# The last feed-forward block's down projection and output store moved to token-major layout, with the gate row and residual turned in advance

A Trainium2 kernel in Tile, reviewed for correctness before it was run.

## The reference

~~~python
import jax
import jax.numpy as jnp
from jax import lax
import numpy as np
D_MODEL = 1024
BATCH = 1
SEQ = 256
DEPTH = 2
GRID_W = 64
CTX_LEN = 256
N_MOD = 9
D_FF = 2816
RMS_EPS = 1e-6
NEG_INF = -1e30
GLA_HEADS = 4
GLA_DK = 128
GLA_DV = 256
GLA_LR = 16
GLA_TAU = 16.0
GLA_CHUNK = 64
NAT_HEADS = 16
NAT_HD = 64
WIN_R = 8
WIN_C = 16
GQA_HEADS = 8
GQA_KV_HEADS = 2
GQA_HD = 128
Q_BLOCK = 128
ROPE_BASE = 10000.0
N_BRANCH = 3
BRANCH_W = GLA_HEADS * GLA_DV
IN_SPLITS = (
    GLA_HEADS * GLA_DK,
    GLA_HEADS * GLA_DK,
    GLA_HEADS * GLA_DV,
    GLA_HEADS * GLA_DV,
    2 * GLA_LR,
    NAT_HEADS * NAT_HD,
    NAT_HEADS * NAT_HD,
    NAT_HEADS * NAT_HD,
    GQA_HEADS * GQA_HD,
    GQA_KV_HEADS * GQA_HD,
    GQA_KV_HEADS * GQA_HD,
    D_MODEL, D_MODEL, D_MODEL,
)
IN_WIDTH = sum(IN_SPLITS)
kernel_name = 'hybrid_gla_natten_gqa_macaron_dit'
def rms_norm(x, g):
    xf = x.astype(jnp.float32)
    y = xf * lax.rsqrt(jnp.mean(xf * xf, axis=-1, keepdims=True) + RMS_EPS)
    return (y * g.astype(jnp.float32)).astype(x.dtype)
def modulate(h, shift, scale):
    return h * (1.0 + scale) + shift
def swiglu(h, w_up, w_down):
    a, b = jnp.split(h @ w_up, 2, axis=-1)
    return (jax.nn.silu(a) * b) @ w_down
def to_heads(t, n):
    b, l, _ = t.shape
    return t.reshape(b, l, n, -1).transpose(0, 2, 1, 3)
def merge_heads(t):
    b, n, l, d = t.shape
    return t.transpose(0, 2, 1, 3).reshape(b, l, n * d)
def flip(t):
    return jnp.flip(t, axis=2)
def rope_1d(x, pos):
    half = x.shape[-1] // 2
    freqs = ROPE_BASE ** (-jnp.arange(half, dtype=jnp.float32) / half)
    ang = pos.astype(jnp.float32)[:, None] * freqs
    cos, sin = jnp.cos(ang), jnp.sin(ang)
    xf = x.astype(jnp.float32)
    x1, x2 = xf[..., :half], xf[..., half:]
    return jnp.concatenate([x1 * cos - x2 * sin, x2 * cos + x1 * sin], axis=-1).astype(x.dtype)
def rope_2d(x, rows, cols):
    half = x.shape[-1] // 2
    return jnp.concatenate([rope_1d(x[..., :half], rows), rope_1d(x[..., half:], cols)], axis=-1)
def grouped_attention(q, k, v):
    b, h, l, d = q.shape
    kvh = k.shape[1]
    nb = l // Q_BLOCK
    qb = jnp.moveaxis(q.reshape(b, kvh, h // kvh, nb, Q_BLOCK, d), 3, 0)
    def block(qi):
        s = jnp.einsum('bkgqd,bksd->bkgqs', qi, k).astype(jnp.float32)
        p = jax.nn.softmax(s, axis=-1).astype(v.dtype)
        return jnp.einsum('bkgqs,bksd->bkgqd', p, v)
    o = lax.map(block, qb)
    return jnp.moveaxis(o, 0, 3).reshape(b, h, l, d)
def neighbourhood_attention(q, k, v, k_ctx, v_ctx, rpb):
    b, n, l, d = q.shape
    rows = l // GRID_W
    kr = min(WIN_R, rows)
    qg = q.reshape(b, n, rows, GRID_W, d)
    kg = k.reshape(b, n, rows, GRID_W, d)
    vg = v.reshape(b, n, rows, GRID_W, d)
    col = jnp.arange(GRID_W)
    c_start = jnp.clip(col - WIN_C // 2, 0, GRID_W - WIN_C)
    col_mask = (col[None, :] >= c_start[:, None]) & (col[None, :] < c_start[:, None] + WIN_C)
    dc = jnp.clip(col[None, :] - col[:, None] + WIN_C - 1, 0, 2 * WIN_C - 2)
    rpb_c = rpb.astype(jnp.float32)[:, :, dc]
    def row_block(r):
        r_start = jnp.clip(r - kr // 2, 0, rows - kr)
        k_s = lax.dynamic_slice_in_dim(kg, r_start, kr, axis=2)
        v_s = lax.dynamic_slice_in_dim(vg, r_start, kr, axis=2)
        q_r = lax.dynamic_index_in_dim(qg, r, axis=2, keepdims=False)
        dr = r_start + jnp.arange(kr) - r + WIN_R - 1
        bias = rpb_c[:, dr].transpose(0, 2, 1, 3)
        s = jnp.einsum('bhqd,bhikd->bhqik', q_r, k_s).astype(jnp.float32) + bias
        s = jnp.where(col_mask[:, None, :], s, NEG_INF).reshape(b, n, GRID_W, kr * GRID_W)
        s_ctx = jnp.einsum('bhqd,bhcd->bhqc', q_r, k_ctx).astype(jnp.float32)
        p = jax.nn.softmax(jnp.concatenate([s, s_ctx], axis=-1), axis=-1).astype(v.dtype)
        p_lat = p[..., :kr * GRID_W].reshape(b, n, GRID_W, kr, GRID_W)
        return (jnp.einsum('bhqik,bhikd->bhqd', p_lat, v_s)
                + jnp.einsum('bhqc,bhcd->bhqd', p[..., kr * GRID_W:], v_ctx))
    o = lax.map(row_block, jnp.arange(rows))
    return jnp.moveaxis(o, 0, 2).reshape(b, n, l, d)
def gla_chunk_scan(q, k, v, log_a, s0):
    b, n, l, _ = q.shape
    dv = v.shape[-1]
    nc = l // GLA_CHUNK
    def chunks(t):
        return t.astype(jnp.float32).reshape(b, n, nc, GLA_CHUNK, t.shape[-1])
    qc, kc, vc = chunks(q), chunks(k), chunks(v)
    g = jnp.cumsum(chunks(log_a), axis=3)
    g_last = g[:, :, :, -1, :]
    q_e = qc * jnp.exp(g)
    k_in = kc * jnp.exp(-g)
    k_end = kc * jnp.exp(g_last[:, :, :, None, :] - g)
    lower = jnp.tril(jnp.ones((GLA_CHUNK, GLA_CHUNK), dtype=bool))
    att = jnp.where(lower, jnp.einsum('bhnid,bhnjd->bhnij', q_e, k_in), 0.0)
    o_intra = jnp.einsum('bhnij,bhnjv->bhniv', att, vc)
    def step(state, inp):
        q_t, k_t, v_t, gl_t = inp
        o_t = jnp.einsum('bhcd,bhdv->bhcv', q_t, state)
        state = jnp.exp(gl_t)[..., None] * state + jnp.einsum('bhcd,bhcv->bhdv', k_t, v_t)
        return state, o_t
    xs = tuple(jnp.moveaxis(t, 2, 0) for t in (q_e, k_end, vc, g_last))
    _, o_inter = lax.scan(step, s0.astype(jnp.float32), xs)
    return (o_intra + jnp.moveaxis(o_inter, 0, 2)).reshape(b, n, l, dv)
def gla_final_state(k, v, log_a):
    g = jnp.cumsum(log_a.astype(jnp.float32), axis=2)
    k_dec = k.astype(jnp.float32) * jnp.exp(g[:, :, -1:, :] - g)
    return jnp.einsum('bhld,bhlv->bhdv', k_dec, v.astype(jnp.float32))
def gla_bidir(q, k, v, la_f, la_b, s_f, s_b):
    o_f = gla_chunk_scan(q, k, v, la_f, s_f)
    o_b = flip(gla_chunk_scan(flip(q), flip(k), flip(v), flip(la_b), s_b))
    return o_f + o_b
def gla_log_decay(fg, w2, b2, direction):
    z = fg[..., direction * GLA_LR:(direction + 1) * GLA_LR] @ w2[direction] + b2[direction]
    return to_heads(jax.nn.log_sigmoid(z.astype(jnp.float32)) / GLA_TAU, GLA_HEADS)
def gla_branch(p, pc, fg_w2, fg_b, gain, need_ctx):
    k = to_heads(p[1], GLA_HEADS)
    v = to_heads(p[2], GLA_HEADS)
    kc = to_heads(pc[1], GLA_HEADS)
    vc = to_heads(pc[2], GLA_HEADS)
    lac_f = gla_log_decay(pc[4], fg_w2, fg_b, 0)
    lac_b = gla_log_decay(pc[4], fg_w2, fg_b, 1)
    s_f = gla_final_state(kc, vc, lac_f)
    s_b = gla_final_state(flip(kc), flip(vc), flip(lac_b))
    q = to_heads(p[0], GLA_HEADS) * GLA_DK ** -0.5
    o = gla_bidir(q, k, v, gla_log_decay(p[4], fg_w2, fg_b, 0), gla_log_decay(p[4], fg_w2, fg_b, 1), s_f, s_b)
    y = merge_heads(rms_norm(o, gain).astype(p[3].dtype)) * jax.nn.silu(p[3])
    if not need_ctx:
        return y, None
    qc = to_heads(pc[0], GLA_HEADS) * GLA_DK ** -0.5
    zero = jnp.zeros_like(s_f)
    oc = gla_bidir(qc, kc, vc, lac_f, lac_b, zero, zero)
    return y, merge_heads(rms_norm(oc, gain).astype(pc[3].dtype)) * jax.nn.silu(pc[3])
def nat_branch(p, pc, q_gain, k_gain, rpb, need_ctx):
    k = rms_norm(to_heads(p[1], NAT_HEADS), k_gain)
    v = to_heads(p[2], NAT_HEADS)
    kc = rms_norm(to_heads(pc[1], NAT_HEADS), k_gain)
    vc = to_heads(pc[2], NAT_HEADS)
    q = rms_norm(to_heads(p[0], NAT_HEADS), q_gain) * NAT_HD ** -0.5
    y = merge_heads(neighbourhood_attention(q, k, v, kc, vc, rpb))
    if not need_ctx:
        return y, None
    qc = rms_norm(to_heads(pc[0], NAT_HEADS), q_gain) * NAT_HD ** -0.5
    return y, merge_heads(grouped_attention(qc, kc, vc))
def gqa_branch(p, pc, q_gain, k_gain, rows, cols, need_ctx):
    k = rope_2d(rms_norm(to_heads(p[1], GQA_KV_HEADS), k_gain), rows, cols)
    v = to_heads(p[2], GQA_KV_HEADS)
    kc = rms_norm(to_heads(pc[1], GQA_KV_HEADS), k_gain)
    vc = to_heads(pc[2], GQA_KV_HEADS)
    q = rope_2d(rms_norm(to_heads(p[0], GQA_HEADS), q_gain), rows, cols) * GQA_HD ** -0.5
    y = merge_heads(grouped_attention(q, jnp.concatenate([kc, k], axis=2), jnp.concatenate([vc, v], axis=2)))
    if not need_ctx:
        return y, None
    qc = rms_norm(to_heads(pc[0], GQA_HEADS), q_gain) * GQA_HD ** -0.5
    return y, merge_heads(grouped_attention(qc, kc, vc))
def token_mixer(u, uc, rows, cols, w_in, gla_fg_w2, gla_fg_b, gla_norm_g, nat_q_norm, nat_k_norm,
                nat_rpb, gqa_q_norm, gqa_k_norm, w_branch, w_out, need_ctx):
    split_at = [int(s) for s in np.cumsum(IN_SPLITS)[:-1]]
    p = jnp.split(u @ w_in, split_at, axis=-1)
    pc = jnp.split(uc @ w_in, split_at, axis=-1)
    outs = (
        gla_branch(p[0:5], pc[0:5], gla_fg_w2, gla_fg_b, gla_norm_g, need_ctx),
        nat_branch(p[5:8], pc[5:8], nat_q_norm, nat_k_norm, nat_rpb, need_ctx),
        gqa_branch(p[8:11], pc[8:11], gqa_q_norm, gqa_k_norm, rows, cols, need_ctx),
    )
    def merge(ys, gates):
        z = jax.nn.sigmoid(gates[0]) * (ys[0] @ w_branch[0])
        for i in range(1, N_BRANCH):
            z = z + jax.nn.sigmoid(gates[i]) * (ys[i] @ w_branch[i])
        return z @ w_out
    y = merge([o[0] for o in outs], p[11:14])
    yc = merge([o[1] for o in outs], pc[11:14]) if need_ctx else None
    return y, yc
def setup_inputs(seed: int = 0) -> dict:
    key = jax.random.key(seed)
    ks = jax.random.split(key, 20)
    f32 = jnp.float32
    def dense(k, shape, fan_in):
        return jax.random.normal(k, shape, f32) * fan_in ** -0.5
    def gain(k, shape):
        return 1.0 + 0.1 * jax.random.normal(k, shape, f32)
    return {
        'x': jax.random.normal(ks[0], (BATCH, SEQ, D_MODEL), f32),
        'c': jax.random.normal(ks[1], (BATCH, D_MODEL), f32),
        'ctx': jax.random.normal(ks[2], (BATCH, CTX_LEN, D_MODEL), f32),
        'c_ctx': jax.random.normal(ks[3], (D_MODEL,), f32),
        'w_mod': dense(ks[4], (DEPTH, D_MODEL, N_MOD * D_MODEL), D_MODEL),
        'b_mod': 0.01 * jax.random.normal(ks[5], (DEPTH, N_MOD * D_MODEL), f32),
        'norm_g': gain(ks[6], (DEPTH, 3, D_MODEL)),
        'ffn_w_in': dense(ks[7], (DEPTH, 2, D_MODEL, 2 * D_FF), D_MODEL),
        'ffn_w_out': dense(ks[8], (DEPTH, 2, D_FF, D_MODEL), D_FF),
        'w_in': dense(ks[9], (DEPTH, D_MODEL, IN_WIDTH), D_MODEL),
        'gla_fg_w2': dense(ks[10], (DEPTH, 2, GLA_LR, GLA_HEADS * GLA_DK), GLA_LR),
        'gla_fg_b': 0.1 * jax.random.normal(ks[11], (DEPTH, 2, GLA_HEADS * GLA_DK), f32),
        'gla_norm_g': gain(ks[12], (DEPTH, GLA_DV)),
        'nat_q_norm': gain(ks[13], (DEPTH, NAT_HD)),
        'nat_k_norm': gain(ks[14], (DEPTH, NAT_HD)),
        'nat_rpb': 0.2 * jax.random.normal(ks[15], (DEPTH, NAT_HEADS, 2 * WIN_R - 1, 2 * WIN_C - 1), f32),
        'gqa_q_norm': gain(ks[16], (DEPTH, GQA_HD)),
        'gqa_k_norm': gain(ks[17], (DEPTH, GQA_HD)),
        'w_branch': dense(ks[18], (DEPTH, N_BRANCH, BRANCH_W, D_MODEL), BRANCH_W),
        'w_out': dense(ks[19], (DEPTH, D_MODEL, D_MODEL), D_MODEL),
    }
def reference(x, c, ctx, c_ctx, w_mod, b_mod, norm_g, ffn_w_in, ffn_w_out, w_in, gla_fg_w2, gla_fg_b,
              gla_norm_g, nat_q_norm, nat_k_norm, nat_rpb, gqa_q_norm, gqa_k_norm, w_branch, w_out):
    n_tok = x.shape[1]
    t = jnp.arange(n_tok, dtype=jnp.int32)
    rows = t // GRID_W
    cols = t % GRID_W
    h = ctx
    s_c = jax.nn.silu(c)
    s_cc = jax.nn.silu(c_ctx)
    for l in range(DEPTH):
        need_ctx = l < DEPTH - 1
        sh1, sc1, g1, sh2, sc2, g2, sh3, sc3, g3 = jnp.split((s_c @ w_mod[l] + b_mod[l])[:, None, :], N_MOD, axis=-1)
        ch1, cs1, cg1, ch2, cs2, cg2, ch3, cs3, cg3 = jnp.split(s_cc @ w_mod[l] + b_mod[l], N_MOD, axis=-1)
        x = x + 0.5 * g1 * swiglu(modulate(rms_norm(x, norm_g[l, 0]), sh1, sc1), ffn_w_in[l, 0], ffn_w_out[l, 0])
        h = h + 0.5 * cg1 * swiglu(modulate(rms_norm(h, norm_g[l, 0]), ch1, cs1), ffn_w_in[l, 0], ffn_w_out[l, 0])
        y, yc = token_mixer(
            modulate(rms_norm(x, norm_g[l, 1]), sh2, sc2), modulate(rms_norm(h, norm_g[l, 1]), ch2, cs2),
            rows, cols, w_in[l], gla_fg_w2[l], gla_fg_b[l], gla_norm_g[l], nat_q_norm[l], nat_k_norm[l],
            nat_rpb[l], gqa_q_norm[l], gqa_k_norm[l], w_branch[l], w_out[l], need_ctx)
        x = x + g2 * y
        x = x + 0.5 * g3 * swiglu(modulate(rms_norm(x, norm_g[l, 2]), sh3, sc3), ffn_w_in[l, 1], ffn_w_out[l, 1])
        if need_ctx:
            h = h + cg2 * yc
            h = h + 0.5 * cg3 * swiglu(modulate(rms_norm(h, norm_g[l, 2]), ch3, cs3), ffn_w_in[l, 1], ffn_w_out[l, 1])
    return x
_drawn_inputs = setup_inputs
def setup_inputs(seed=0):
    import zlib
    import numpy as np
    out = dict(_drawn_inputs(seed))
    spreads = {}
    factors = {'nat_q_norm': 8.0, 'nat_k_norm': 8.0, 'nat_rpb': 8.0, 'gqa_q_norm': 8.0, 'gqa_k_norm': 8.0}
    for name, (base, spread) in spreads.items():
        noise = np.random.default_rng([zlib.crc32(name.encode()), seed]).standard_normal(out[name].shape)
        drawn = base * np.exp(spread * noise) if base else spread * noise
        out[name] = jnp.asarray(drawn.astype(out[name].dtype))
    for name, factor in factors.items():
        out[name] = (out[name] * factor).astype(out[name].dtype)
    return out
~~~

## The kernel before

This version passed the check below.

Parts that the change does not touch are left out, as marked.

~~~python
from contextlib import ExitStack
import numpy as np
import concourse.bacc as bacc
import concourse.bass as bass
import concourse.tile as tile
from concourse import mybir
from concourse._compat import with_exitstack
from concourse.bass_utils import run_bass_kernel_spmd
F32 = mybir.dt.float32
F32R = mybir.dt.float32r
I32 = mybir.dt.int32
AF = mybir.ActivationFunctionType
ALU = mybir.AluOpType
AX = mybir.AxisListType
P = 128
D = 1024
KT = D // P
LAT = 256
CTX = 256
NT = LAT + CTX
TT = NT // P
DEPTH = 2
D_FF = 2816
NH = D_FF // P
GRID_W = 64
WIN_C = 16
EPS = 1e-6
NEG_INF = -1e30
C_GQ, C_GK, C_GV, C_GG, C_FG = 0, 512, 1024, 2048, 3072
C_NQ, C_NK, C_NV = 3104, 4128, 5152
C_QQ, C_QK = 6176, 7200
C_GATE = 7712
RAW_BUFS = 3
SPLIT_BUFS = 3
SPLIT_AHEAD = 2
SLOTS = 54
LANES = 2
PE_MARGIN = 0.5
OTHER_SLACK = 0.1
QUEUE = 1.0
MOD_PACE = 42.0
# ... lines 42 to 125 left out
class Engine:
    def __init__(self, prog, key, engine):
        self.prog, self.key, self.engine = prog, key, engine
    def __getattr__(self, name):
        real = getattr(self.engine, name)
        def call(*args, **kw):
            if name == "dma_start":
                self.prog.clock.dma(args[0])
# ... lines 134 to 138 left out
class Gated(Engine):
    def __getattr__(self, name):
        real = getattr(self.engine, name)
        prog, key = self.prog, self.key
        def call(*args, **kw):
            ins, outs = operands(name, args, kw)
            clock = prog.clock
# ... lines 146 to 159 left out
class Program:
    def __init__(self, nc, rpool, wpool):
# ... lines 162 to 177 left out
        self.chains = {}
    def banks(self, n):
        while len(self.free) < n:
            yield None
        self.free.sort()
        self.floors = [self.free.pop(0) for _ in range(n)]
    def release(self, n):
        self.free += [self.clock.last] * n
    def later(self, gen, key=None):
        if key is None:
            self.urgent.append(gen)
# ... lines 189 to 217 left out
    def flush(self):
        while self.urgent:
            self.round_or_stall()
    def chunk(self, src, a, b, fn, split=True, halves=False, kept=False):
        self.items.append(("c", (src, a, b, split, halves), fn))
        if kept:
            self.kept.add(sum(it[0] == "c" for it in self.items))
    def call(self, fn):
        self.items.append(("f", None, fn))
    def start(self, name, make, lanes=1):
        self.sides[name] = {"gens": make(), "live": [], "lanes": lanes}
    def side(self, name, make, lanes=1):
        self.call(lambda: self.start(name, make, lanes))
    def finish(self, name):
        def run():
            self.hurry = name
# ... lines 234 to 274 left out
    def round_or_stall(self):
# ... lines 276 to 280 left out
        self.clock.t["PE"] = max(self.clock.now + 0.01, min(wakes))
    def tick(self, weight=0.0):
        self.round()
    def run(self):
# ... lines 285 to 287 left out
        def load(n):
            while state["loaded"] < min(len(specs), n):
                j = state["loaded"]
                src, a, b = specs[j][:3]
                raw = self.rpool.tile([P, a, b], F32, name="w_raw", tag="r", padded_shape=[P, 1024 // b, b])
# ... lines 293 to 299 left out
        def splitter():
            for j, (src, a, b, do, halves) in enumerate(specs):
# ... lines 302 to 304 left out
                hi = self.wpool.tile([P, a, b], F32, name="w_hi", tag="w", padded_shape=[P, 1024 // b, b])
                lo = self.wpool.tile([P, a, b], F32, name="w_lo", tag="w", padded_shape=[P, 1024 // b, b])
# ... lines 307 to 351 left out
def tile_backbone(ctx: ExitStack, tc: tile.TileContext, I: dict, out: bass.AP):
    nc = tc.nc
    PS = bass.MemoryType.PSUM
    cst = ctx.enter_context(tc.tile_pool(name="cst", bufs=1))
    lay = ctx.enter_context(tc.tile_pool(name="lay", bufs=1))
    sml = ctx.enter_context(tc.tile_pool(name="sml", bufs=4))
    slot = ctx.enter_context(tc.tile_pool(name="slot", bufs=SLOTS))
    upool = ctx.enter_context(tc.tile_pool(name="upool", bufs=16))
    rpool = ctx.enter_context(tc.tile_pool(name="rpool", bufs=RAW_BUFS))
    wpool = ctx.enter_context(tc.tile_pool(name="wpool", bufs=2 * SPLIT_BUFS))
    psa = ctx.enter_context(tc.tile_pool(name="psa", bufs=4, space=PS))
    psd = ctx.enter_context(tc.tile_pool(name="psd", bufs=4, space=PS))
# ... lines 364 to 371 left out
    def S(name):
        return slot.tile([P, 512], F32, name=name, tag="s")
# ... lines 374 to 378 left out
    def U(name):
        return upool.tile([P, 512], F32, name=name, tag="u")
    accs = []
    def acc_bank(name):
        t = psa.tile([P, 512], F32, name=name, tag="a")
# ... lines 384 to 387 left out
    def side_bank(name):
        t = psd.tile([P, 512], F32, name=name, tag="d")
# ... lines 390 to 392 left out
    def mm(o, a, b, start, stop):
        pe.matmul(o, a, b, start=start, stop=stop)
    def gmm(o, a, b, start, stop):
        yield from gpe.matmul(o, a, b, start=start, stop=stop)
    def gmm3(o, w, x, start, stop):
# ... lines 398 to 400 left out
        yield from gmm(o, wl, xh, False, stop)
    def mm3(o, w, x, start, stop):
        (wh, wl), (xh, xl) = w, x
        mm(o, wh, xh, start, False)
# ... lines 405 to 407 left out
    def balanced_copy(o, i):
# ... lines 409 to 411 left out
        else:
            dve.tensor_copy(o, i)
    def gated_copy(o, i):
        if clock.t["ACT"] < clock.t["DVE"]:
            yield from gact.copy(o, i)
# ... lines 417 to 421 left out
    def rsqrt(src, n, scale, room=None):
        v, s, y, a = (sml.tile([P, 32], F32, name=f"rs_{x}", tag=f"rs_{x}")[:, :n] for x in "vsya")
# ... lines 424 to 435 left out
    ident = cst.tile([P, P], F32, name="ident")
    act.dma_start(ident, I["k_ident"])
    tri = cst.tile([P, 3, P], F32, name="tri")
    colmask = cst.tile([P, GRID_W], F32, name="colmask")
    ones = cst.tile([P, P], F32, name="ones")
    dve.memset(ones, 1.0)
    x = [cst.tile([P, NT], F32, name=f"x{k}") for k in range(KT)]
    scv = cst.tile([P, KT, 32], F32, name="scv")
# ... lines 444 to 476 left out
    def first_u(j):
        ps = side_bank("mod_t")
        mod_sum(ps, st["first_ev"])
        t = sml.tile([P, 4, 2], F32, name="mod_s", tag="mod_s")
# ... lines 481 to 486 left out
        A = prog.now(norm_scale(0, 0, 2 * j, 2 * j + 2))
# ... lines 488 to 506 left out
    def first_tokens():
        cs, halves = st.pop("cs"), st.pop("x_in")
        part = sml.tile([P, 2, TT], F32, name="ssp", tag="ssp")
# ... lines 510 to 526 left out
        ss = sml.tile([P, TT], F32, name="ss0", tag="ss0")
# ... lines 528 to 550 left out
    def load_vectors(l):
        stg = lay.tile([P, P], F32, name="vec_in", tag="vec_in")
# ... lines 553 to 560 left out
    def turn_vectors(l):
# ... lines 562 to 564 left out
        vec = lay.tile([P, 100], F32, name=f"vec{l}")
        dve.tensor_copy(vec, pt[:, :100])
        st["vec", l] = vec
        mod = lay.tile([P, 72, 2], F32, name=f"mod{l}")
        st["mod", l] = mod
    def half_gains(l):
        vec = st["vec", l]
        half = lay.tile([P, 4], F32, name=f"half{l}")
# ... lines 573 to 619 left out
    def mod_side(blocks):
# ... lines 621 to 623 left out
        )
    def mod_need(l, k0, k1):
        def run():
            prog.hurry = "mods"
# ... lines 628 to 655 left out
    def norm_chain(l, i, r, n):
# ... lines 657 to 679 left out
        B = mod[:, 24 * i : 24 * i + 8, :]
        nt = ps[:, LAT:]
        for k in range(KT):
# ... lines 683 to 688 left out
            while r == 0 and n > LAT and k == 3 and st["done"][1] < 4:
                yield None
        prog.release(1)
    def norm_start(l, i, r, n):
        prog.norms.append(norm_chain(l, i, r, n))
# ... lines 694 to 696 left out
    def norm_fill(l, i, blocks):
        evs = []
        for b in blocks:
            ps = side_bank("mod")
            ws = st.pop(("mod_w", b))
            for h in range(2):
                for kt in range(4 * h, 4 * h + 4):
                    mod_mm(ps, kt, ws[kt])
                prog.tick(0.2)
            ev = S("mod_ev")
            act.copy(ev, ps)
            evs.append((b, ev))
        def late():
            for b, ev in evs:
                yield from prog.banks(1)
                ps = side_bank("mod_t")
                for j in range(4):
                    yield from gpe.transpose(ps[:, j * P : (j + 1) * P], ev[:, j * P : (j + 1) * P], ident)
                t = sml.tile([P, 4, 2], F32, name="mod_s", tag="mod_s")
                src = ps.rearrange("p (b q r) -> p b q r", b=4, q=4)[:, :, :, 0:2].rearrange("p b q r -> p b r q")
                yield from gdve.tensor_reduce(t, src, axis=AX.X, op=ALU.add)
                l, g = b
                bias = st["vec", l][:, 4 * g : 4 * g + 4].unsqueeze(2).broadcast_to([P, 4, 2])
                yield from gdve.tensor_tensor(st["mod", l][:, 4 * g : 4 * g + 4, :], t, bias, op=ALU.add)
                prog.release(1)
        if evs:
            prog.start(("mods", l, i), lambda: iter([late()]))
    def norm_diag(rstd, n):
        nt = n // P
        dg = S("n_diag")[:, :n]
        for t in range(nt):
            yield from gdve.tensor_scalar(dg[:, t * P : (t + 1) * P], ident, rstd[:, t : t + 1], None, op0=ALU.mult)
        return dg
    def norm_scale(l, i, k0, k1):
        vec, mod = st["vec", l], st["mod", l]
        A = sml.tile([P, KT, 2], F32, name="n_A", tag="n_A")[:, : k1 - k0, :]
        g = vec[:, 72 + 8 * i + k0 : 72 + 8 * i + k1].unsqueeze(2).broadcast_to([P, k1 - k0, 2])
        sc = mod[:, 24 * i + 8 + k0 : 24 * i + 8 + k1, :]
        yield from gdve.scalar_tensor_tensor(A, sc, 1.0, g, op0=ALU.add, op1=ALU.mult)
        return A
    def norm(l, i, n, blocks):
        def run():
            if n == LAT:
                norm_start(l, i, 0, n)
            norm_fill(l, i, blocks)
        prog.call(run)
    def wsrc(w, k0, k1, c0, c1):
        return w[k0 * P : k1 * P, c0:c1].rearrange("(k p) n -> p k n", p=P)
    def ffn(l, i, which, n, square, ahead=(), lead=None):
        w_up, w_dn = I["ffn_w_in"][l, which], I["ffn_w_out"][l, which]
        hold = {}
        def up(mp, part, kh, both=False):
            def fn(w):
                if both and part == 0:
                    hold["w"] = w
                    return
                ws = [(0, hold["w"]), (1, w)] if both else [(part, w)]
                for p, _ in ws:
                    if kh == 0:
                        hold[p] = [acc_bank("up") for _ in range(2)]
                parts = [slice(r, r + LAT) for r in range(0, n, LAT)] if both else [slice(0, n)]
                order = [(kk, r) for r in range(len(parts)) for kk in range(4)]
                for kk, r in sorted(order) if lead and both else order:
                    k, c = 4 * kh + kk, parts[r]
                    if lead and both:
                        lead(k, r)
                    elif both:
                        need(r, k)
                    uh, ul = st["u"][k]
                    for p, (wh, wl) in ws:
                        for m in range(2):
                            s = slice(m * P, (m + 1) * P)
                            mm3(hold[p][m][:, c], (wh[:, kk, s], wl[:, kk, s]), (uh[:, c], ul[:, c]), k + r == 0, k == KT - 1 and c is parts[-1])
                        prog.tick(0.25 * (c.stop - c.start) / NT)
                if kh:
                    for p, _ in ws:
                        evac(mp, p)
            return fn
        def evac(mp, part):
            for m in range(2):
# ... lines 777 to 780 left out
                else:
                    h = S("ff_h")[:, :n]
                    dve.tensor_tensor(h, hold["a", m], hold[1][m][:, :n], op=ALU.mult)
                    def split(h=h, j=2 * mp + m):
                        hi, lo = SS("ff_h2", n)
                        yield from split_to(hi, lo, h)
                        hold["h", j] = (r32(hi), r32(lo))
                    prog.later(split())
        def gates():
            g = sml.tile([P, KT, 2], F32, name="ff_g", tag="ff_g")
            dve.tensor_scalar(g, st["mod", l][:, 24 * i + 16 : 24 * i + 24, :], 0.5, None, op0=ALU.mult)
            hold["g"] = g
        def update(f, c, ps):
            r = c.start // LAT
            dve.scalar_tensor_tensor(x[f][:, c], ps, hold["g"][:, f, r : r + 1], x[f][:, c], op0=ALU.mult, op1=ALU.add)
        def last_down(ks):
            def part(w, k0, k1, r):
                wh, wl = w
                c = slice(r * LAT, (r + 1) * LAT)
                for k in range(k0, k1):
                    hh, hl = hold["h", k]
                    for m in range(2):
                        s = slice(m * P, (m + 1) * P)
                        o = hold["d", r][m][:, :LAT]
                        mm3(o, (wh[:, k - k0, s], wl[:, k - k0, s]), (hh[:, c], hl[:, c]), k == ks[0][0], k == ks[-1][1] - 1)
                    prog.tick(0.125)
            def start(w):
                for r in range(2):
                    hold["d", r] = [acc_bank("dn") for _ in range(2)]
                    part(w, *ks[0], r)
            def keep(w):
                hold["dw"] = w
            def rest(w):
                for r in range(2):
                    part(hold["dw"], *ks[1], r)
                    part(w, *ks[2], r)
                    c = slice(r * LAT, (r + 1) * LAT)
                    for m in range(2):
                        update(6 + m, c, hold["d", r][m][:, :LAT])
                        prog.drain("sq")
                        prog.now(norm_square(6 + m, c))
                    norm_start(*square, r, n)
            return [(start, False), (keep, True), (rest, False)]
        def down(fp, k0, k1, first, last, final):
            def fn(w):
                wh, wl = w
                if first:
                    hold["d"] = [acc_bank("dn") for _ in range(2)]
                for k in range(k0, k1):
                    for m in range(2):
                        s = slice(m * P, (m + 1) * P)
                        mm3(
                            hold["d"][m][:, :n],
                            (wh[:, k - k0, s], wl[:, k - k0, s]),
                            hold["h", k],
                            first and k == k0,
                            last and k == k1 - 1,
                        )
                    prog.tick(0.25 * n / NT)
                if not last:
                    return
                for m in range(2):
                    f = 2 * fp + m
                    for r in range(n // LAT):
                        c = slice(r * LAT, (r + 1) * LAT)
                        update(f, c, hold["d"][m][:, c])
                if final and square:
                    for m in range(2):
                        prog.later(norm_square(2 * fp + m, slice(0, n)), "sq")
                if final and not square:
                    prog.later(store(fp))
            return fn
        for a, b in ((0, 12), (12, NH)):
            for mp in range(a // 2, b // 2):
                both = mp == 0
                order = [(0, 0), (1, 0), (0, 1), (1, 1)] if mp == 0 else [(0, 0), (0, 1), (1, 0), (1, 1)]
                for j, (part, kh) in enumerate(order):
                    c0 = part * D_FF + mp * 256
                    prog.chunk(wsrc(w_up, 4 * kh, 4 * kh + 4, c0, c0 + 256), 4, 256, up(mp, part, kh, both), halves=lead and both, kept=both and part == 0)
                if both and lead:
                    prog.call(late_load)
                    prog.call(lambda: mod_side(st["mod_blocks"]))
            if a == 0:
                mod_need(l, 24 * i + 16, 24 * i + 24)
                prog.call(gates)
                if late_vectors:
                    prog.call(late_vectors.pop())
            for fp in range(4):
                if a and fp == 0:
                    if square:
                        mod_need(square[0], 24 * square[1], 24 * square[1] + 16)
                    mod_prefetch(("ahead", l, i), ahead)
                if a and fp == 3 and square:
                    ks = [(a, a + 2), (a + 2, a + 6), (a + 6, b)]
                    for (k0, k1), (fn, kept) in zip(ks, last_down(ks)):
                        prog.chunk(wsrc(w_dn, k0, k1, fp * 256, fp * 256 + 256), k1 - k0, 256, fn, kept=kept)
                    continue
                for k0 in range(a, b, 4):
                    k1 = min(k0 + 4, b)
                    prog.chunk(
                        wsrc(w_dn, k0, k1, fp * 256, fp * 256 + 256),
                        k1 - k0,
                        256,
                        down(fp, k0, k1, k0 == a, k1 == b, b == NH),
                    )
        if ahead:
            prog.finish(("ahead", l, i))
    def proj_f(l, c0, n, evac, w=None, ksrc="u"):
        w = I["w_in"][l] if w is None else w
        hold = {}
        def use(kh):
            def fn(p):
                wh, wl = p
                if kh == 0:
                    hold["b"] = [acc_bank("pf") for _ in range(2)]
                for kk in range(4):
                    k = 4 * kh + kk
                    uh, ul = st[ksrc][k]
                    for m in range(2):
                        s = slice(m * P, (m + 1) * P)
                        mm3(hold["b"][m][:, :n], (wh[:, kk, s], wl[:, kk, s]), (uh[:, :n], ul[:, :n]), k == 0, k == KT - 1)
                    prog.tick(0.25 * n / NT)
                if kh == 1:
                    for m in range(2):
                        evac(m, hold["b"][m][:, :n])
            return fn
        for kh in range(2):
            prog.chunk(wsrc(w, 4 * kh, 4 * kh + 4, c0, c0 + 256), 4, 256, use(kh))
    def proj_f2(l, specs, first):
        hold = {}
        def use(kh, j):
            def fn(p):
                hold["w", j] = p
                if j == 0:
                    return
                if kh == 0:
                    hold["b"] = [acc_bank("pf") for _ in range(4)]
                for r in range(2):
                    c = slice(r * LAT, (r + 1) * LAT)
                    for kk in range(4):
                        k = 4 * kh + kk
# ... lines 922 to 924 left out
                        for i, (_, n, _) in enumerate(specs):
                            if c.start >= n:
                                continue
                            wh, wl = hold["w", i]
                            for m in range(2):
                                s = slice(m * P, (m + 1) * P)
                                o = hold["b"][2 * i + m][:, c]
                                mm3(o, (wh[:, kk, s], wl[:, kk, s]), (uh[:, c], ul[:, c]), k + r == 0, k == KT - 1 and c.stop == n)
                            prog.tick(0.125)
                if kh == 1:
                    for i, (_, n, evac) in enumerate(specs):
                        for m in range(2):
                            evac(m, hold["b"][2 * i + m][:, :n])
            return fn
        for kh in range(2):
            for j, (c0, n, _) in enumerate(specs):
                prog.chunk(wsrc(I["w_in"][l], 4 * kh, 4 * kh + 4, c0, c0 + 256), 4, 256, use(kh, j), kept=j == 0)
    def proj_t(l, c0, tiles, evac):
        hold = {}
        def use(c):
            def fn(p):
                wh, wl = p
                if c == 0:
                    hold["b"] = [acc_bank("pt") for _ in range(tiles)]
                for t in range(tiles):
                    s = slice(t * P, (t + 1) * P)
                    for j in range(2):
                        k = 2 * c + j
                        uh, ul = st["u"][k]
                        mm3(hold["b"][t], (uh[:, s], ul[:, s]), (wh[:, j, :], wl[:, j, :]), k == 0, k == KT - 1)
                    if c == 3:
                        evac(t, hold["b"][t])
                    prog.tick(0.25)
            return fn
        for c in range(4):
            prog.chunk(wsrc(I["w_in"][l], 2 * c, 2 * c + 2, c0, c0 + 512), 2, 512, use(c))
    def gla_decay_project(l, nq):
        def w2_load():
            for hp in range(2):
# ... lines 964 to 966 left out
                for d in range(2):
                    src = I["gla_fg_w2"][l, d, :, hp * 256 : (hp + 1) * 256].rearrange("r (h e) -> r h e", h=2)
                    sync.dma_start(wv[16 * d : 16 * d + 16, :, d, :], src)
                    src = I["gla_fg_b"][l, d : d + 1, hp * 256 : (hp + 1) * 256].rearrange("o (h e) -> o h e", h=2)
                    sync.dma_start(wv[96:98, :, d, :], src.broadcast_to([2, 2, P]))
                st["gw2_in", hp] = w
        def w2_split():
            yield from fg_split()
            for hp in range(2):
# ... lines 976 to 982 left out
                yield from gdve.tensor_tensor(w[96:128, :], w[96:128, :], b[96:128, :], op=ALU.subtract)
                yield from gdve.tensor_scalar(w[96:128, :], w[96:128, :], ident[96:128, 97:98], None, op0=ALU.mult)
                yield from gdve.scalar_tensor_tensor(
                    r32(z[96:128, :]), b[96:128, :], ident[96:128, 96:97], w[96:128, :], op0=ALU.mult, op1=ALU.add
                )
                st["gw2", hp] = r32(z)
        def fg_load():
            st["fg_w"] = S("fg_w")[:, : KT * 32].rearrange("p (k n) -> p k n", k=KT)
            sync.dma_start(st["fg_w"], wsrc(I["w_in"][l], 0, KT, C_FG, C_FG + 32))
        def fg_split():
            hi, lo = (a.rearrange("p (k n) -> p k n", k=KT) for a in SS("fg_w2", KT * 32))
            yield from split_to(hi, lo, st["fg_w"])
            st["fg_w"] = r32(hi), r32(lo)
        def fg():
            wh, wl = st.pop("fg_w")
            ps = acc_bank("fg")
            for k in range(KT):
                mm3(ps[:32, :], (wh[:, k, :], wl[:, k, :]), st["u"][k], k == 0, k == KT - 1)
            f = S("fg")
            act.copy(r32(f[:32, :]), ps[:32, :])
            act.copy(r32(f[64:96, :]), ps[:32, :])
            dve.tensor_tensor(r32(f[32:64, :]), ps[:32, :], f[:32, :], op=ALU.subtract)
            dve.tensor_scalar(r32(f[96:128, :]), colmask[96:128, 0:1].broadcast_to([32, NT]), 0.0, 1.0, op0=ALU.mult, op1=ALU.add)
            st["fg"] = r32(f)
        prog.call(fg_load)
        prog.call(w2_load)
        gla_project(l, 0, nq, lambda: prog.side("w2", lambda: iter([w2_split()])))
        prog.call(fg)
        prog.finish("w2")
    def gla_project(l, hp, nq, middle=None):
        def evq(m, ps):
# ... lines 1014 to 1028 left out
    def gla_head(l, h, nq):
# ... lines 1030 to 1067 left out
        def scaled(d):
            egs[d] = sml.tile([P, 3 * TT], F32, name="g_eg", tag="g_eg", bufs=8)
# ... lines 1070 to 1171 left out
        ss = sml.tile([P, TT], F32, name="g_ss", tag="g_ss")
# ... lines 1173 to 1236 left out
    def attn_weights(res, heads, tables, need_ctx):
# ... lines 1238 to 1265 left out
        def maxima(it):
            hd, i = it
            nb = blocks[i]
            mx[it] = sml.tile([P, 2], F32, name="a_mx", tag="a_mx", bufs=12)[:, :nb]
# ... lines 1270 to 1276 left out
        def exps(it):
            nb = blocks[it[1]]
            w = NT // nb
            sm[it] = sml.tile([P, 2], F32, name="a_sm", tag="a_sm", bufs=12)[:, :nb]
# ... lines 1281 to 1286 left out
        def normalise(it):
            nb = blocks[it[1]]
            w = NT // nb
            rs = sml.tile([P, 2], F32, name="a_rs", tag="a_rs", bufs=12)[:, :nb]
# ... lines 1291 to 1334 left out
        for hd, i in turns:
            yield from turn(hd, i)
    def turn_split(kind, key, rows, j, gain, reverse):
        nt = len(rows)
        n = nt * P
# ... lines 1340 to 1371 left out
    def head_norm(raw, hd, nb):
        ss = sml.tile([P, 32], F32, name="h_ss", tag="h_ss")
# ... lines 1374 to 1525 left out
    def gqa_head(h, need_ctx, there=None):
# ... lines 1527 to 1534 left out
        yield from prog.banks(1)
        po = side_bank("q_o")
        yield from attn_values([po], res, lambda _, t: tuple(a[:, kv * P : (kv + 1) * P] for a in st["qv", t]), need_ctx)
        hi, lo = SS("y2", n)
        yield from split_to(hi, lo, po[:, :n])
        prog.release(1)
        st["y2"][h] = (r32(hi), r32(lo))
    def split_y1(n):
        st["y1"] = []
        for j in range(KT):
# ... lines 1545 to 1550 left out
            prog.now(split())
    def branch(l, i, n, ready=None, middle=None, gates=None):
        def gate(mp, i=i):
            def ev(m, ps):
# ... lines 1555 to 1560 left out
        def product(mp):
            def ev(m, ps):
                f = 2 * mp + m
                t = st["th"].pop((i, f))
                if i == 0:
                    if m == 0:
                        st["zt"] = SS("z", n)
                    z = st["zt"][m]
                    dve.scalar_tensor_tensor(z, t, 1.0, ps, op0=ALU.add, op1=ALU.mult)
                    st["z", f] = z
                else:
                    w = S("m_w")[:, :n]
                    dve.scalar_tensor_tensor(w, t, 1.0, ps, op0=ALU.add, op1=ALU.mult)
                    z = st["z", f]
                    dve.tensor_tensor(z, z, w, op=ALU.add)
                if i == 2:
                    def split():
                        hi, lo = SS("z_2", n)
                        yield from split_to(hi, lo, z)
                        st["zs"][f] = (r32(hi), r32(lo))
                    prog.later(split())
            proj_f(l, 256 * mp, n, ev, w=I["w_branch"][l, i], ksrc=f"y{i}")
        done = st["gated"]
        for b in gates or (i,):
            for mp in range(4 if gates else 2):
                if (l, b, mp) not in done:
                    gate(mp, b)
                    done.add((l, b, mp))
        if ready:
            ready()
        for mp in range(4):
            if (l, i, mp) not in done:
                gate(mp)
            product(mp)
            if mp == 1 and middle:
                middle()
    def merge_out(l, n):
        hold = {}
        def gates():
            g = sml.tile([P, KT, 2], F32, name="mx_g", tag="mx_g")
            dve.tensor_scalar(g, st["mod", l][:, 40:48, :], 0.5, None, op0=ALU.mult)
            hold["g"] = g
        def update(f, c, ps):
            r = c.start // LAT
            dve.scalar_tensor_tensor(x[f][:, c], ps, hold["g"][:, f, r : r + 1], x[f][:, c], op0=ALU.mult, op1=ALU.add)
            prog.drain("sq")
            prog.now(norm_square(f, c))
        def last_fn(kh):
            def fn(w):
                hold[kh] = w
                if kh == 0:
                    return
                for r in range(2):
                    c = slice(r * LAT, (r + 1) * LAT)
                    ps = [acc_bank("pf")[:, :LAT] for _ in range(2)]
                    for k in range(KT):
                        wh, wl = hold[k // 4]
                        zh, zl = st["zs"][k]
                        for m in range(2):
                            s = slice(m * P, (m + 1) * P)
                            mm3(ps[m], (wh[:, k % 4, s], wl[:, k % 4, s]), (zh[:, c], zl[:, c]), k == 0, k == KT - 1)
                        prog.tick(0.125)
                    for m in range(2):
                        update(6 + m, c, ps[m])
                    norm_start(l, 2, r, n)
            return fn
        mod_need(l, 40, 48)
        prog.call(gates)
        mod_need(l, 48, 64)
        for mp in range(4):
            if mp == 3 and n > LAT:
                for kh in range(2):
                    prog.chunk(wsrc(I["w_out"][l], 4 * kh, 4 * kh + 4, 768, 1024), 4, 256, last_fn(kh), kept=kh == 0)
                break
            def ev(m, ps, mp=mp):
                f = 2 * mp + m
                if f < 6 or n == LAT:
                    for r in range(n // LAT):
                        c = slice(r * LAT, (r + 1) * LAT)
                        dve.scalar_tensor_tensor(
                            x[f][:, c], ps[:, c], hold["g"][:, f, r : r + 1], x[f][:, c], op0=ALU.mult, op1=ALU.add
                        )
                prog.later(norm_square(f, slice(0, n)), "sq")
            proj_f(l, 256 * mp, n, ev, w=I["w_out"][l], ksrc="zs")
    def mixer(l, ahead):
        need_ctx = l < DEPTH - 1
        nq = NT if need_ctx else LAT
        n = nq
        def reset():
            st["y2"] = [None] * KT
            st["zs"], st["th"] = {}, {}
            st["gq"], st["gk"], st["gv"] = {}, {}, {}
            for key in [k for k in st if k in ("fg", "y1") or k[0] in ("gw2", "nraw", "nv", "qrot", "qk", "qv")]:
                del st[key]
            act.preload_act_table_set("natural_log_exp_and_others")
        prog.call(reset)
        gla_decay_project(l, nq)
        prog.side("gla", lambda: (gla_head(l, h, nq) for h in range(4)), lanes=2)
        gla_project(l, 1, nq)
        nat_project(l, 0, nq)
        nat_project(l, 1, nq, "q")
        prog.finish("gla")
        prog.call(lambda: prog.paused.add("mods"))
        heads = [lambda j=j: nat_pair(l, j, need_ctx) for j in range(8)]
        heads += [lambda h=h: gqa_head(h, need_ctx, (lambda: "y1" in st) if need_ctx else None) for h in range(8)]
        prog.side("heads", lambda: (make() for make in heads), lanes=LANES)
        nat_project(l, 1, nq, "kv")
        def wait(there):
            def run():
                while not there():
                    prog.round_or_stall()
            prog.call(run)
        def ready1():
            wait(lambda: all(("y1", j) in st for j in range(8)))
            prog.call(lambda: split_y1(n))
        if need_ctx:
            gla_gate(l, nq)
            branch(l, 0, n)
            gqa_project(l, nq)
        else:
            gqa_project(l, nq)
            gla_gate(l, nq)
            branch(l, 0, n)
        branch(l, 1, n, ready=ready1, gates=None if need_ctx else (1, 2))
        def ready2():
            prog.finish("heads")
            prog.call(lambda: prog.paused.discard("mods"))
        branch(l, 2, n, ready=ready2, middle=lambda: mod_prefetch(("ahead", l), ahead))
        merge_out(l, n)
        prog.finish(("ahead", l))
    def store(fp):
        yield from prog.banks(1)
        ps = side_bank("o_t")
        for t in range(2):
            for m in range(2):
                yield from gpe.transpose(
                    ps[:, (2 * t + m) * P : (2 * t + m + 1) * P], x[2 * fp + m][:, t * P : (t + 1) * P], ident
                )
        o = S("o")
        yield from gated_copy(o, ps)
        prog.release(1)
        sync.dma_start(
            out[0, :, fp * 256 : (fp + 1) * 256].rearrange("(t p) c -> p t c", p=P),
            o.rearrange("p (t c) -> p t c", t=2),
        )
    prog.call(first_load)
    prog.call(first_tokens)
    fill = {(0, 1): [(0, 16)], (0, 2): [(0, 17)], (1, 0): [(1, 4)], (1, 1): [(1, 15)], (1, 2): [(1, 16), (1, 17)]}
    filled = [b for bs in fill.values() for b in bs]
    st["mod_blocks"] = [(l, g) for l in range(DEPTH) for g in range(18) if (l, g) not in filled][4:]
    def other_vectors():
        turn_vectors(1)
        for l in range(DEPTH):
            half_gains(l)
    late_vectors = [other_vectors]
    for l in range(DEPTH):
        last = l == DEPTH - 1
        n = LAT if last else NT
        ffn(l, 0, 0, NT, (l, 1), fill[l, 1], None if l else lead)
        norm(l, 1, NT, fill[l, 1])
        mixer(l, fill[l, 2])
        norm(l, 2, n, fill[l, 2])
        if last:
            ffn(l, 2, 1, n, None)
        else:
            ffn(l, 2, 1, n, (l + 1, 0), fill[l + 1, 0])
            norm(l + 1, 0, n, fill[l + 1, 0])
    prog.run()
def shape_constants():
    i = np.arange(P)
    same = (i[:, None] // 64) == (i[None, :] // 64)
    upper = same & (i[:, None] <= i[None, :])
    tri = np.stack([upper, same & (i[:, None] >= i[None, :]), upper | ~same], axis=1)
    col = (GRID_W - 1) - i % GRID_W
    start = np.clip(col - WIN_C // 2, 0, GRID_W - WIN_C)
    key = np.arange(GRID_W)
    inside = (key[None, :] >= start[:, None]) & (key[None, :] < start[:, None] + WIN_C)
    tok = np.arange(LAT)
    freqs = (np.float32(10000.0) ** (-np.arange(32, dtype=np.float32) / np.float32(32))).astype(np.float32)
    ang_r = (tok // GRID_W).astype(np.float32)[:, None] * freqs
    ang_c = (tok % GRID_W).astype(np.float32)[:, None] * freqs
    cos = np.concatenate([np.cos(ang_r), np.cos(ang_r), np.cos(ang_c), np.cos(ang_c)], axis=1)
    sin = np.concatenate([-np.sin(ang_r), np.sin(ang_r), -np.sin(ang_c), np.sin(ang_c)], axis=1)
    def tiles(a):
        return np.ascontiguousarray(a.reshape(2, P, P).transpose(1, 0, 2).astype(np.float32))
    return {
        "k_ident": np.eye(P, dtype=np.float32),
        "k_tri": tri.astype(np.float32),
        "k_colmask": np.where(inside, 0.0, NEG_INF).astype(np.float32),
        "k_rope": np.stack([tiles(cos), tiles(sin)], axis=1),
    }
def kernel(**inputs):
# ... lines 1753 to 1755 left out
    aps = {
        k: nc.dram_tensor(k, v.shape, mybir.dt.from_np(v.dtype), kind="ExternalInput").ap() for k, v in arrays.items()
    }
    out = nc.dram_tensor("out_0_dram", (1, LAT, D), F32, kind="ExternalOutput").ap()
# ... lines 1760 to 1764 left out
~~~

## The change

The last feed-forward block used to compute its down projection feature-major, update `x` in place, transpose the result and then store it. It now uses the hidden tiles as the stationary operand, so the sums come out with tokens on partitions and go to DRAM without a transpose at the tail. A side task started midway through the up projection prepares the rest: it spreads the gate over all partitions through a diagonal and a ones matmul, and it transposes the residual `x`. All 22 hidden tiles are kept until the single down pass over two column halves of 512.

~~~diff
--- before.py
+++ after.py
@@ -843,15 +843,57 @@
                     f = 2 * fp + m
                     for r in range(n // LAT):
                         c = slice(r * LAT, (r + 1) * LAT)
                         update(f, c, hold["d"][m][:, c])
-                if final and square:
+                if final:
                     for m in range(2):
                         prog.later(norm_square(2 * fp + m, slice(0, n)), "sq")
-                if final and not square:
-                    prog.later(store(fp))
             return fn
-        for a, b in ((0, 12), (12, NH)):
+        rows = {}
+        def turn_rows():
+            for c in range(2):
+                dg = S("o_dg")
+                yield from gdve.tensor_tensor(
+                    dg.rearrange("p (f e) -> p f e", f=4),
+                    ident.unsqueeze(1).broadcast_to([P, 4, P]),
+                    hold["g"][:, 4 * c : 4 * c + 4, 0].unsqueeze(2).broadcast_to([P, 4, P]),
+                    op=ALU.mult,
+                )
+                yield from prog.banks(1)
+                ps = side_bank("o_g")
+                yield from gmm(ps, ones, dg, True, True)
+                rows["g", c] = S("o_gr")
+                yield from gated_copy(rows["g", c], ps)
+                prog.release(1)
+                for t in range(2):
+                    yield from prog.banks(1)
+                    ps = side_bank("o_t")
+                    for f in range(4):
+                        yield from gpe.transpose(ps[:, f * P : (f + 1) * P], x[4 * c + f][:, t * P : (t + 1) * P], ident)
+                    rows["x", c, t] = S("o_x")
+                    yield from gated_copy(rows["x", c, t], ps)
+                    prog.release(1)
+        def down_rows(c, kc):
+            def fn(w):
+                wh, wl = w
+                if kc == 0:
+                    hold["d"] = [acc_bank("dn") for _ in range(2)]
+                for t in range(2):
+                    s = slice(t * P, (t + 1) * P)
+                    for j in range(2):
+                        k = 2 * kc + j
+                        hh, hl = hold["h", k]
+                        mm3(hold["d"][t], (hh[:, s], hl[:, s]), (wh[:, j, :], wl[:, j, :]), k == 0, k == NH - 1)
+                    prog.tick(0.25)
+                    if kc == NH // 2 - 1:
+                        o = S("o")
+                        for h in range(2):
+                            e = slice(256 * h, 256 * h + 256)
+                            dve.tensor_tensor(o[:, e], hold["d"][t][:, e], rows["g", c][:, e], op=ALU.mult)
+                            dve.tensor_tensor(o[:, e], o[:, e], rows["x", c, t][:, e], op=ALU.add)
+                            sync.dma_start(out[0, s, 512 * c + 256 * h : 512 * c + 256 * h + 256], o[:, e])
+            return fn
+        for a, b in ((0, 12), (12, NH)) if square else ((0, NH),):
             for mp in range(a // 2, b // 2):
                 both = mp == 0
                 order = [(0, 0), (1, 0), (0, 1), (1, 1)] if mp == 0 else [(0, 0), (0, 1), (1, 0), (1, 1)]
                 for j, (part, kh) in enumerate(order):
@@ -859,19 +901,28 @@
                     prog.chunk(wsrc(w_up, 4 * kh, 4 * kh + 4, c0, c0 + 256), 4, 256, up(mp, part, kh, both), halves=lead and both, kept=both and part == 0)
                 if both and lead:
                     prog.call(late_load)
                     prog.call(lambda: mod_side(st["mod_blocks"]))
-            if a == 0:
+                if mp == 4 and not square:
+                    mod_need(l, 24 * i + 16, 24 * i + 24)
+                    prog.call(gates)
+                    prog.side("rows", lambda: iter([turn_rows()]))
+            if a == 0 and square:
                 mod_need(l, 24 * i + 16, 24 * i + 24)
                 prog.call(gates)
                 if late_vectors:
                     prog.call(late_vectors.pop())
+            if not square:
+                prog.finish("rows")
+                for c in range(2):
+                    for kc in range(NH // 2):
+                        prog.chunk(wsrc(w_dn, 2 * kc, 2 * kc + 2, 512 * c, 512 * c + 512), 2, 512, down_rows(c, kc))
+                break
             for fp in range(4):
                 if a and fp == 0:
-                    if square:
-                        mod_need(square[0], 24 * square[1], 24 * square[1] + 16)
+                    mod_need(square[0], 24 * square[1], 24 * square[1] + 16)
                     mod_prefetch(("ahead", l, i), ahead)
-                if a and fp == 3 and square:
+                if a and fp == 3:
                     ks = [(a, a + 2), (a + 2, a + 6), (a + 6, b)]
                     for (k0, k1), (fn, kept) in zip(ks, last_down(ks)):
                         prog.chunk(wsrc(w_dn, k0, k1, fp * 256, fp * 256 + 256), k1 - k0, 256, fn, kept=kept)
                     continue
@@ -1687,23 +1738,8 @@
             prog.call(lambda: prog.paused.discard("mods"))
         branch(l, 2, n, ready=ready2, middle=lambda: mod_prefetch(("ahead", l), ahead))
         merge_out(l, n)
         prog.finish(("ahead", l))
-    def store(fp):
-        yield from prog.banks(1)
-        ps = side_bank("o_t")
-        for t in range(2):
-            for m in range(2):
-                yield from gpe.transpose(
-                    ps[:, (2 * t + m) * P : (2 * t + m + 1) * P], x[2 * fp + m][:, t * P : (t + 1) * P], ident
-                )
-        o = S("o")
-        yield from gated_copy(o, ps)
-        prog.release(1)
-        sync.dma_start(
-            out[0, :, fp * 256 : (fp + 1) * 256].rearrange("(t p) c -> p t c", p=P),
-            o.rearrange("p (t c) -> p t c", t=2),
-        )
     prog.call(first_load)
     prog.call(first_tokens)
     fill = {(0, 1): [(0, 16)], (0, 2): [(0, 17)], (1, 0): [(1, 4)], (1, 1): [(1, 15)], (1, 2): [(1, 16), (1, 17)]}
     filled = [b for bs in fill.values() for b in bs]
~~~

## The check

The check is the build for the chip, then a run in the instruction-level simulator with its race detector on. The run must end, and the outputs must be finite and agree with the reference within bounds. The ways it can end:

A. it passes
B. a data race: two accesses to the same memory (SBUF, PSUM or DRAM) that nothing orders, a PSUM bank conflict among them
C. a semaphore race: a wait that different increments can meet, or an increment or clear that is not ordered with a wait and can change what the wait sees
D. deadlock or hang: instructions wait on each other for ever, whether the build finds the cycle, the simulator stops, or the run times out
E. NaN or inf turns up in an output or on the way
F. wrong values: finite, but they differ from the reference by more than the check allows
G. a read of memory that was never written or still holds another tile's data, or an access out of bounds
H. the build refuses the kernel: no space, an operand or instruction that the hardware rules do not allow, or a check of the builder such as low-precision accumulation
I. the chip stops the program with an error

## The review, before the run

**Hidden tiles, the longest-lived buffers.** With `((0, NH),)`, all 22 `hold["h", k]` are live before the first down chunk. `SLOTS` is 54.
- `SS` is not shown, but `st["zt"] = SS("z", n)` with `z = st["zt"][m]` suggests that two 256-wide halves share one 512-wide slot. That gives 22 slots for the hidden tiles, 2 `o_gr`, 4 `o_x` and a few temporaries, about 36 in all.
- If `SS` took two slots even here, the peak would be 44 + 6 + 2 `ff_a` (presumably one slot per `m`) + 2 `ff_h` = 54. That still fits, and `ff_a` and `ff_h` are free again before `o` is first written. `o_dg` is dead by then.

**Split before use.** `prog.later(split())` for mp 10 produces h 20 and 21. They are first read at kc = 10, after ten other down chunks. The old order gave only two chunks of slack for the same tiles.

**Gate.**
- `mod_need(l, 24 * i + 16, 24 * i + 24)` and `gates` still precede the use, now after mp 4 instead of mp 5. The side task is started by a later item, so `hold["g"]` exists when `turn_rows` runs.
- `o_dg[p, f, e] = ident[p, e] * g[p, 4c+f]`, and `ones`ᵀ times it gives `g[e, 4c+f]` in every row. Column `f*128+e` is feature `512c + 128f + e`, which is the order of `down_rows`. All 512 columns and 128 partitions are written. The operands are plain F32.

**Residual.** Four transposes fill each `o_x` bank: `x[4 * c + f][:, t * P : (t + 1) * P]` into columns f·128. `update` is no longer called in this block, so `x` keeps the value from `merge_out`. The residual is therefore added exactly once.

**Side banks.** Every `side_bank` follows `prog.banks(1)` and is matched by `prog.release(1)` after the copy: three per c, six in all. `prog.finish("rows")` precedes the first down chunk, so `rows` is complete at evacuation.

**Accumulators.**
- Two full banks per c, one per t. `k = 2 * kc + j` runs 0..21, with start at k = 0 and stop at `NH - 1` = 21. Each group has its own bank, so no start flag clears a neighbour's bits. The Trainium skill's page "PSUM — Partial Sum Buffer" scopes that clearing to one bank.
- Half c = 0 is evacuated at kc = 10, before c = 1 takes its pair. `psa` has four banks.

**Operands.** `hh[:, s]` is [128, 128] and `wh[:, j, :]` is [128, 512], the same roles as in `proj_t`. The chunk shape (2, 512) matches `padded_shape`. The last rows are 20·128 to 2816. No weight pair outlives its own function, so `kept` is not needed.

**Evacuation.** The first `tensor_tensor` has one PSUM input, within the one-PSUM-tensor limit for VectorE in the same skill page. The second is SBUF only. Each DMA reads the half of `o` just finished while VectorE writes the other half. Tile orders write before DMA.

**Output.** The eight DMAs cover (t, c, h) disjointly: 128 tokens by 256 features each, the full 256 × 1024.

**Control flow.** `break` skips the feature-major loop only when `square` is None. `ahead` is empty there, so no `finish` waits on a side task that was never started. The removed `square` tests sit in code that now runs only with `square` set. `late_vectors` is popped by the first block, which has `square`. No caller of `store` remains.

**Numerics.** The result is the same three-product split sum, now accumulated once over 22 tiles, then `d*g + x` in fp32.

**Least trusted place.** The slot budget over the merged up phase, together with the scheduling helpers that are left out (`mod_need`, `finish`, `round`). Both counts above fit, and `side` and `finish` are used as `w2` uses them.

Chances: A 0.86, B 0.01, C 0.01, D 0.04, E 0.01, F 0.02, G 0.02, H 0.02, I 0.01.

Forecast: A

## The result

The version passed the check. It also gave the right result on a Trainium2 chip.

## Which parts matter

Each of these was run through the same check:

- the change without its part at lines 1691 to 1705 (from `def store(fp):`) of the kernel before: passed the check

## Why

**Result.** The version passed the check and gave the right result on a Trainium2 chip. The reasons below come from reading the code. Every slip named is marked as not run.

**Residual added once.** The new last block never calls `update`, so `x` keeps the value `merge_out` left. `turn_rows` transposes that value into `rows["x", c, t]`, and `down_rows` adds it with one `op=ALU.add`. Had the block kept the feature-major `update` before the transposes, the down product would have been counted twice, giving finite wrong values (not run).

**Column order of the gate row.** `o_dg[p, f, e]` is `ident[p, e]` times the gate of feature tile `4 * c + f` at partition p. Each column has one non-zero entry, so `gmm(ps, ones, dg, True, True)` puts the gate of feature 512c + 128f + e in column 128f + e of every row. The transposes use the same order through `ps[:, f * P : (f + 1) * P]` and `x[4 * c + f]`, and so does the weight slice `512 * c, 512 * c + 512`. Index 0 in `hold["g"][:, 4 * c : 4 * c + 4, 0]` is the latent gate, which `update` used for columns starting at 0. Index 1 would have applied the context gate (not run).

**Order of the side work.** The `gates` call is queued before `prog.side("rows", ...)`, so `hold["g"]` exists when the generator starts. `prog.finish("rows")` is queued before the first down chunk, so every `rows` entry is set when `down_rows` evacuates. Without that line, a lagging side task would leave a missing key while the program is being traced (not run).

**Accumulation.** `k = 2 * kc + j` runs from 0 to 21, with start at 0 and stop at `NH - 1`. The two token tiles have separate banks from `acc_bank("dn")`. The Trainium skill's page "PSUM — Partial Sum Buffer" says a group's first matmul clears written-bits only in its own bank, so neither group disturbs the other.

**Hidden tiles.** The single pass `((0, NH),)` queues the up chunks of all 22 tiles before the down chunks; the last splits go through `prog.later`. Using the old split together with `break` would have stopped after 12 tiles, and `hold["h", 12]` would have been missing at kc = 6 (not run).

**Slots.** With two slots per hidden pair, and one slot for each `ff_a` (whose allocation is not shown), the end of the up phase needs at most 44 + 6 + 2 + 2 = 54, which equals `SLOTS`. `o_dg` does not add to that peak: the second `o_dg` is read by its matmul before `o_gr` and the two `o_x` of c = 1 are written. It therefore stands beside at most three of the six row tiles. At the first output tiles the count is 44 + 6 + 2 = 52. If a pair shares one slot, the margin is wide.

**Output.** Each DMA reads the half of `o` that the two vector instructions before it wrote, and Tile orders that read. The next half is other bytes. The eight targets cover 256 × 1024 without overlap.

**The removed function.** The change without the removal of `def store(fp):` passed too. The call `prog.later(store(fp))` was already replaced, so the definition is unused and its removal is neutral.

**Not settled.** The real slot peak, the bodies of `SS`, `mod_need` and `finish`, the size of the numeric error and any gain in time are not shown.

## On a chip

The result states that this version also gave the right result on a Trainium2 chip, so correctness there does not rest on the simulator alone. Nothing shown gives its time on the chip, or says how many runs or inputs were tried there.

## The review in hindsight

The forecast was right. The step that decided it was following one element through the new layout: the diagonal, the ones matmul, the four transposes and the 512-wide weight slice all give feature 512c + 128f + e. Together with "`update` is no longer called in this block", that closed the two most likely ways to wrong values.

The slot count covered the main risk of merging the two up passes. Its remark "`o_dg` is dead by then" holds for the first write of `o`, since `prog.finish("rows")` comes before the down chunks, but it does not cover the end of the up phase, where the side task may still be running. There the code supports the total in another way: when the second `o_dg` is alive, three of the six row tiles are still unwritten, so it cannot push the count past 54. The conclusion stands.

The observation that no caller of `store` remains agrees with the run that kept the function and passed.

## What to carry to other kernels

When a product changes from feature-major to token-major, write the index of one element for the gate, the residual, the weights and the output, and check that all four agree. Check also that an in-place residual update has gone if the residual is now added at the end. When two passes are merged, recount the tiles that stay alive together against the pool, including what a side task holds at that moment. Give an accumulation group its own PSUM bank if its start falls while another group is open in the same quadrants, since the first matmul of a group clears the written-bits of its whole bank in the quadrants it writes.
